# Per-head product of x with y transposed, in bf16

A Trainium2 kernel in Tile, and a series of changes to it. Each change is traced through the code, then its result is given.

The kernel computes `x @ y.T` for 96 batch-head pairs. SP loads `x` and `y` into five rotating `slots`. ScalarE, VectorE and GpSimd cast them to bf16 and lay them out in `keep` and in the zeroed `xbs`, and VectorE transposes 32x32 blocks into `xTs` and `yTs`. TensorE runs a loop of 6 turns that fills the two four-bank PSUM tiles `pms`; ScalarE copies each into a half of a slot, and SP stores the 48 results, while half of the rows of result 41 go a second way through `picked` and `kept`. All of it stands in one critical section, where `emit` and `need` keep tables of writers, readers and semaphore counts and issue the waits by hand; the transfers of slot `i` count on the semaphore `dma{i}`, 16 each.

## The reference

~~~python
import numpy as np
def setup_inputs():
    batch, n_heads, seq_t, seq_s, channels = 8, 12, 512, 512, 64
    return {
        "x": np.random.randn(batch, n_heads, seq_t, channels).astype(np.float32),
        "y": np.random.randn(batch, n_heads, seq_s, channels).astype(np.float32),
    }
def reference(x: np.ndarray, y: np.ndarray) -> np.ndarray:
    return np.einsum('bhtc,bhsc->bhts', x, y).astype(np.float32)
import numpy as _np_drawn
_drawn = setup_inputs
def setup_inputs():
    _np_drawn.random.seed(105514959)
    return _drawn()
~~~

## The kernel

This version passes the check below.

~~~python
from contextlib import ExitStack
import concourse.bass as bass
import concourse.tile as tile
from concourse import bass_utils, mybir
from concourse._compat import with_exitstack
@with_exitstack
def kernel_body(
    ctx: ExitStack,
    tc: tile.TileContext,
    x: bass.AP,
    y: bass.AP,
    out: bass.AP,
):
    nc = tc.nc
    B, H, T, C = x.shape
    _, _, S, _ = y.shape
    P = 128
    G = 16
    Q = P // G
    R = T // Q
    NG = B * H // G
    NH = 2 * NG
    V = G // 4
    K = 8
    E = R // K
    D = 32
    SLOTS = 5
    TURNS = NH // 2
    SPLIT = V * NH - 2 * V + 1
    GROUP = 4
    MANY = 2
    BANKS = MANY * K + 2
    BEHIND = {SPLIT: range(3), SPLIT + 4: range(3, 5)}
    APART = ((32, 4, 0), (33, 4, 8), (52, 11, 16), (53, 11, 38))
    REST = 60
    TURN = 4 * V
    fp32 = mybir.dt.float32
    bf16 = mybir.dt.bfloat16
    u32 = mybir.dt.uint32
    COPY = mybir.ActivationFunctionType.Copy
    assert C == 2 * D and S == T and R == 2 * D and Q * V == D
    xv = x.rearrange("b h t c -> (b h t c)").rearrange("(g p n) -> g p n", p=P, n=R * C)
    yv = y.rearrange("b h t c -> (b h t c)").rearrange("(g p n) -> g p n", p=P, n=R * C)
    ov = out.rearrange("b h t s -> (b h t s)").rearrange(
        "(o u h q n) -> o h q u n", u=2, h=V, q=Q * E, n=K * S
    )
    sb = ctx.enter_context(tc.tile_pool(name="sb", bufs=1))
    ps = ctx.enter_context(tc.tile_pool(name="ps", bufs=1, space=bass.MemoryType.PSUM))
    slots = [sb.tile([P, K * S], fp32, name=f"slot{i}") for i in range(SLOTS)]
    keep = sb.tile([P, (NG - 1) * R * D + (2 * NG - 1) * R // 2 * D], u32, name="keep")
    xks = [
        keep[:, i * R * D:(i + 1) * R * D].bitcast(bf16).rearrange("p (r c) -> p r c", c=C)
        for i in range(NG - 1)
    ]
    y_places = [
        keep[:, (2 * (NG - 1) + i) * R // 2 * D:(2 * (NG - 1) + i + 1) * R // 2 * D]
        for i in range(2 * NG - 1)
    ]
    ybs = [y_places[:NG - 1], y_places[NG - 1:]]
    spare = sb.tile([P, 2, D], fp32, name="spare")
    xbs = [sb.tile([P, K * E * D], u32, name=f"xb{half}") for half in range(2)]
    xTs = [sb.tile([P, K * D * E], u32, name=f"xT{i}") for i in range(2)]
    yTs = [sb.tile([P, D * R // 2], u32, name=f"yT{i}") for i in range(2)]
    pms = [ps.tile([P, 4, S], fp32, name=f"pm{i}") for i in range(2)]
    engines = {"act": nc.scalar, "dve": nc.vector, "pool": nc.gpsimd, "pe": nc.tensor, "sp": nc.sync}
    sems, ticks, known, snaps, writer, readers = {}, {}, {e: {} for e in engines}, {}, {}, {}
    def need(name, points, known_by=None, held=None):
        best = {}
        for p, v in points:
            if known[name].get(p, 0) < v:
                best[p] = max(best.get(p, 0), v)
        for p, v in list(best.items()):
            if any(snaps[q, w].get(p, 0) >= v for q, w in best.items() if q != p):
                del best[p]
        if known_by is not None:
            assert all(p in dict(known_by) and v <= dict(known_by)[p] for p, v in best.items())
        for p, v in best.items():
            if held is not None:
                held.append((p, v))
            elif known_by is None:
                engines[name].wait_ge(sems[p], v)
            known[name][p] = v
            for q, w in snaps[p, v].items():
                known[name][q] = max(known[name].get(q, 0), w)
    lanes = {"act": ("act", *(f"ev{i}" for i in range(TURN))), "dve": ("dve", "tr0", "tr1")}
    def emit(name, make, reads=(), writes=(), dma=None, lane=None, known_by=None, held=None):
        points = [writer[r] for r in (*reads, *writes) if r in writer]
        points += [v for w in writes for v in readers.get(w, ())]
        if name == "pool" and name in ticks:
            points.append((name, ticks[name]))
        need(name, points, known_by, held)
        p, step = (lane or name, 1) if dma is None else (f"dma{dma}", 16)
        if p not in sems:
            sems[p] = tc.alloc_semaphore(p)
        if held is not None:
            held.append(make)
        elif make is not None:
            make().then_inc(sems[p], step)
        at = (p, ticks.get(p, 0) + step)
        ticks[p] = at[1]
        snaps[at] = {**known[name], p: at[1]}
        if dma is None:
            for q in lanes.get(name, (name,)):
                snaps[at][q] = ticks.get(q, 0)
        for r in reads:
            readers.setdefault(r, []).append(at)
        for w in writes:
            writer[w], readers[w] = at, []
    made_slots, loaded, held = [], {}, {}
    in_front = ["dve", "pool", "dve", "act"]
    def copy(name, dst, src, reads, writes):
        emit(
            name,
            lambda: nc.scalar.activation(dst, src, COPY)
            if name == "act"
            else engines[name].tensor_copy(dst, src),
            reads,
            writes,
        )
    def both(i):
        return [("slot", i, 0), ("slot", i, 1)]
    def slot():
        made_slots.append(len(made_slots) % SLOTS)
        return made_slots[-1]
    def load(n):
        i = loaded[n] = slot()
        emit(
            "sp",
            lambda: nc.sync.dma_start(slots[i], (yv if n % 2 else xv)[n // 2]),
            writes=both(i),
            dma=i,
        )
    def compress(n):
        i = loaded.pop(n)
        g = n // 2
        if n % 2 == 0:
            xk = g % (NG - 1)
            dst = xks[xk].rearrange("p r c -> p (r c)")
            copy("act", dst, slots[i], both(i), [("xk", xk)])
            return
        ys = slots[i].rearrange("p (r c) -> p r c", c=C)
        for half in range(2):
            b = g % (NG - 1 + half)
            yv2 = ybs[half][b].bitcast(bf16).rearrange("p (j c w) -> p j w c", j=R // 2, w=2)
            for ch in range(2):
                copy(
                    in_front[2 * half + ch],
                    yv2[ch * 64:(ch + 1) * 64],
                    ys[half * 64:(half + 1) * 64, :, ch * D:(ch + 1) * D].rearrange(
                        "p (j w) c -> p j w c", w=2
                    ),
                    both(i),
                    [("yb", half, b, ch)],
                )
    def mix(i, name, part):
        g, half = divmod(i, 2)
        ch, u = divmod(part, 2)
        lo = half * 64 + u * D
        xk = g % (NG - 1)
        xv2 = xbs[half].bitcast(bf16).rearrange("p (k e c u) -> p k e c u", k=K, e=E, u=2)
        copy(
            name,
            xv2[part * D:(part + 1) * D, :, :, :, u],
            xks[xk][lo:lo + D, :, ch * D:(ch + 1) * D].rearrange("p (e k) c -> p k e c", k=K),
            [("xk", xk)],
            [("xb", half, part)],
        )
    def transposes(i):
        g, half = divmod(i, 2)
        b = g % (NG - 1 + half)
        emit(
            "dve",
            lambda: nc.vector.transpose(
                xTs[half].rearrange("p (k r e) -> p k e r", k=K, e=E),
                xbs[half].rearrange("p (k e c) -> p k e c", k=K, e=E),
            ),
            [("xb", half, part) for part in range(4)],
            [("xT", half)],
        )
        emit(
            "dve",
            lambda: nc.vector.transpose(
                yTs[half].rearrange("p (r j) -> p j r", r=D),
                ybs[half][b].rearrange("p (j c) -> p j c", c=D),
            ),
            [("yb", half, b, ch) for ch in range(2)],
            [("yT", half)],
            lane=f"tr{half}",
        )
    def products(o, k):
        half, pm = o // V % 2, k // 4
        turn, at = divmod(2 * o + pm, TURN)
        emit("pe", None, [("xT", half), ("yT", half)], [("pm", pm)],
             known_by=[(f"ev{(at - 2) % TURN}", turn + 1), (f"tr{half}", turn + 1)])
    def four(j, pm):
        half, h = divmod(j, V)
        xT = xTs[half].bitcast(bf16).rearrange("p (k h m) -> p k h m", k=K, h=V)
        yT = yTs[half].bitcast(bf16)
        for b in range(4):
            last = nc.tensor.matmul(
                pms[pm][:, b, :], xT[:, 4 * pm + b, h, :], yT[:, h * S:(h + 1) * S],
                start=True, stop=True,
            )
        return last
    def all_products():
        with nc.tensor.Fori(1, TURNS + 1, 1) as t:
            for j in range(2 * V):
                if j % V == 0:
                    nc.tensor.wait_ge(sems[f"tr{j // V}"], t)
                for pm in range(2):
                    nc.tensor.wait_ge(sems[f"ev{(2 * j + pm - 2) % TURN}"], t)
                    four(j, pm).then_inc(sems["pe"], 1)
                for o in BEHIND:
                    if o % (2 * V) == j:
                        with nc.tensor.If(t == o // (2 * V) + 1):
                            for step in held[o]:
                                if callable(step):
                                    step().then_inc(sems["pe"], 1)
                                else:
                                    nc.tensor.wait_ge(sems[step[0]], step[1])
    kept = keep[:, :BANKS * S].bitcast(fp32)
    runs = kept[:, :MANY * K * S].rearrange("p (j n) -> p j n", j=MANY)
    picked = keep[:, 3 * NG * R // 2 * D:].bitcast(bf16)[:, :BANKS * 96].rearrange("p (b m) -> p b m", b=BANKS)
    def pick():
        half, h = divmod(SPLIT % (2 * V), V)
        xT = xTs[half].bitcast(bf16).rearrange("p (k h q u) -> p k h q u", k=K, h=V, u=2)[:, :, h, :, 0]
        under = [("yb", 1, b, ch) for b in range(NG - 3, NG - 1) for ch in range(2)]
        for at, (p, many, first) in enumerate(APART):
            emit(
                "dve",
                lambda: nc.vector.tensor_copy(
                    picked[:, :MANY * K, p:p + 4 * many - 3:4].rearrange("p (j k) e -> p j k e", j=MANY),
                    xT[:, :, first:first + MANY * many].rearrange("p k (j e) -> p j k e", j=MANY),
                ),
                [("xT", half)],
                [("picked", at)] + (under if at == 0 else []),
            )
        emit(
            "dve",
            lambda: nc.vector.tensor_copy(
                picked[:, MANY * K:, 32::4].rearrange("p b (r c) -> p b r c", c=4),
                xT[:, :, REST:].rearrange("p (c b) r -> p b r c", b=2),
            ),
            [("xT", half)],
            [("picked", len(APART))],
        )
    def pieces(o):
        half, h = divmod(SPLIT % (2 * V), V)
        yT = yTs[half].bitcast(bf16)
        held[o] = []
        for g in BEHIND[o]:
            pm = (g - BEHIND[o][0]) % 2
            banks = range(g * GROUP, min(BANKS, (g + 1) * GROUP))
            def make(banks=banks, pm=pm):
                for b, bank in enumerate(banks):
                    last = nc.tensor.matmul(
                        pms[pm][:96, b, :], picked[:, bank, :], yT[:, h * S:(h + 1) * S],
                        start=True, stop=True,
                    )
                return last
            emit(
                "pe", make, [("picked", at) for at in range(len(APART) + 1)] + [("yT", half)],
                [("pm", pm)], held=held[o],
            )
            copy(
                "act" if pm else "dve", kept[:96, banks[0] * S:(banks[-1] + 1) * S],
                pms[pm].rearrange("p j s -> p (j s)")[:96, :len(banks) * S],
                [("pm", pm)], [("xk", g)],
            )
        need("pe", [v for pm in range(2) for v in readers[("pm", pm)]], held=held[o])
    def step():
        emit(
            "pool",
            lambda: nc.gpsimd.dma_start(
                spare[0:17:4, :, :D // 2], xv[0, 0:5].rearrange("p (a b c) -> p a b c", a=2, c=D)[:, :, 0, :D // 2]
            ),
            writes=["spare"],
            dma="step",
        )
    def send():
        dst = ov[SPLIT // V, SPLIT % V][:, 0]
        for p, many, first in APART:
            name = "sp" if many == 4 else "pool"
            if first == APART[-1][2]:
                step()
            emit(
                name,
                lambda: engines[name].dma_start(
                    dst[first:first + MANY * many].rearrange("(j e) n -> e j n", j=MANY),
                    runs[p:p + 4 * many - 3:4],
                ),
                reads=[("xk", g) for g in range(NG - 1)],
                dma="corner" if name == "sp" else "side",
            )
        emit(
            "sp",
            lambda: nc.sync.dma_start(
                dst[REST:].rearrange("r (c n) -> (r c) n", c=4), kept[32:93:4, MANY * K * S:]
            ),
            reads=[("xk", g) for g in range(NG - 1)],
            dma="corner",
        )
    def store(o, s):
        i, h = divmod(o, V)
        to, src = ov[i, h], slots[s]
        if o == SPLIT:
            to, src = to[:, 1], src[1::2]
        emit("sp", lambda: nc.sync.dma_start(to, src), reads=both(s), dma=s)
    def result(o, s):
        for k in range(0, K, 4):
            pm = k // 4
            products(o, k)
            emit(
                "act",
                lambda: nc.scalar.activation(
                    slots[s][:, k * S:(k + 4) * S], pms[pm].rearrange("p j s -> p (j s)"), COPY
                ),
                [("pm", pm)],
                [("slot", s, pm)],
                lane=f"ev{(2 * o + pm) % TURN}",
            )
        store(o, s)
    def prepare(i):
        if i < NH:
            transposes(i)
        if i + 1 < NH:
            for part in range(4):
                mix(i + 1, "dve", part)
    with tc.tile_critical():
        for at in (TURN - 2, TURN - 1):
            sems[f"ev{at}"] = tc.alloc_semaphore(f"ev{at}")
            ticks[f"ev{at}"] = 1
            nc.scalar.sem_inc(sems[f"ev{at}"], 1)
        for g in range(SLOTS):
            load(g)
        step()
        for half, name in enumerate(("dve", "pool")):
            emit(
                name,
                lambda: engines[name].memset(xbs[half], 0.0),
                writes=[("xb", half, part) for part in range(4)],
            )
        front = []
        for n in range(2 * NG):
            if n == 11:
                result(3, slot())
            compress(n)
            mix(n // 4, "pool", n % 4)
            if n == 4:
                transposes(0)
            if n < 5:
                load(n + SLOTS)
            elif n in (6, 8):
                load(n // 2 + 7)
            elif n < 10:
                front.append(slot())
            if n > 7 and n < 11:
                result(n - 8, front[n - 8])
            if n == 9:
                transposes(1)
        prepare(2)
        for o in range(V, V * NH):
            result(o, slot())
            if o in BEHIND:
                pieces(o)
            if o == max(BEHIND):
                send()
            if o % V == V - 1:
                prepare(o // V + 2)
            if o == SPLIT - V - 1:
                pick()
        all_products()
        need("pool", [(p, ticks[p]) for p in ("dmaside", "dmastep")])
        need("dve", [("dmacorner", ticks["dmacorner"])])
        for i, name in enumerate(("dve", "dve", "dve", "dve", "act")):
            need(name, [(f"dma{i}", ticks[f"dma{i}"])])
_INS = ['x', 'y']
_OUTS = [((8, 12, 512, 512), 'float32')]
def kernel(**inputs):
    import numpy as _np
    import concourse.bacc as _bacc
    import concourse.tile as _tile
    from concourse import mybir as _mybir
    from concourse.bass_utils import run_bass_kernel_spmd as _run
    nc = _bacc.Bacc("TRN2", target_bir_lowering=False, num_devices=1)
    arrays, args = {}, []
    for name in _INS:
        a = _np.ascontiguousarray(inputs[name])
        if a.dtype.kind in "iu":
            a = a.astype(_np.int64)
        arrays[f"in_{name}_dram"] = a
        args.append(nc.dram_tensor(f"in_{name}_dram", a.shape, _mybir.dt.from_np(a.dtype), kind="ExternalInput").ap())
    for i, (shape, dtype) in enumerate(_OUTS):
        dt = _mybir.dt.from_np(_np.dtype(dtype))
        args.append(nc.dram_tensor(f"out_{i}_dram", shape, dt, kind="ExternalOutput").ap())
    with _tile.TileContext(nc) as tc:
        kernel_body(tc, *args)
    r = _run(nc, [arrays], core_ids=[0])
    got = tuple(r.results[0][f"out_{i}_dram"] for i in range(len(_OUTS)))
    return got[0]
~~~

## The check

Each version is built for the chip and then run in the instruction-level simulator with its race detector on. The run must end, and the outputs must be finite and agree with the reference within bounds. A version can fail by a data race (a PSUM bank conflict among them), a semaphore race, a deadlock, NaN or inf, wrong values, a read of memory that it has not written, or a refusal by the build. The simulator fills memory that was never written with NaN and refuses most reads of bytes that still belong to an earlier tile. Tile gives a tile its slot at its first write; tiles of one tag take their slots in the order in which the code first writes them, while other ready work may be reordered; a deadlock over slots is found when the kernel is built.

## Change 1, to the kernel above

This one passes the check and is taken as given; a later change starts from it.

~~~diff
--- before.py
+++ after.py
@@ -326,7 +326,7 @@
         if i + 1 < NH:
             for part in range(4):
                 mix(i + 1, "dve", part)
-    with tc.tile_critical():
+    with tc.tile_critical() as section:
         for at in (TURN - 2, TURN - 1):
             sems[f"ev{at}"] = tc.alloc_semaphore(f"ev{at}")
             ticks[f"ev{at}"] = 1
~~~

## Change 2, to the kernel above

~~~diff
--- before.py
+++ after.py
@@ -372,8 +372,10 @@
         all_products()
         need("pool", [(p, ticks[p]) for p in ("dmaside", "dmastep")])
         need("dve", [("dmacorner", ticks["dmacorner"])])
-        for i, name in enumerate(("dve", "dve", "dve", "dve", "act")):
-            need(name, [(f"dma{i}", ticks[f"dma{i}"])])
+        need("dve", [(f"dma{s}", ticks[f"dma{s}"]) for s in range(SLOTS) if s != made_slots[-1]])
+    count = nc.gpsimd.alloc_register("count")
+    nc.gpsimd.reg_mov(count, ticks[f"dma{made_slots[-1]}"])
+    nc.gpsimd.wait_ge(sems[f"dma{made_slots[-1]}"], nc.gpsimd.snap(count))
 _INS = ['x', 'y']
 _OUTS = [((8, 12, 512, 512), 'float32')]
 def kernel(**inputs):
~~~

The wait for the last store's slot moves behind the critical section, onto GpSimd with its count in a register, and the other slots are awaited on VectorE. Two things are to be checked: whether the `need("dve", ...)` call covers every transfer of the four other slots, and whether the register move and `wait_ge` stay behind the section in GpSimd's order.

`slot()` is called 60 times, for 12 loads and 48 results, and hands out the five slots in rotation. Each slot gets 12 transfers of 16, so `ticks` ends at 192 for `dma0` to `dma4`, and `made_slots[-1]` is 4. The call on VectorE names `dma0` to `dma3` at 192, their full totals. The four other slots are covered.

`nc.gpsimd.wait_ge` stands outside the section. It reads a register and a semaphore but no tile, so Tile has no access from which to draw an edge to the section, which it schedules as one unit. The register move and the wait are ready from the start, and they go in front of it.

GpSimd then asks for `dma4` at 192 before any of its own work. On SP, `load(6)` into `slots[1]` needs `pool` >= 3, GpSimd's copy in `compress(1)`. On VectorE, `transposes(0)` needs `pool` >= 7, the copy of `mix(0, "pool", 3)`. `pool` stays at 0, SP stops after six loads, and `dma4` stays at 16. The missing 176 come from transfers of that same section, so the circle is closed.

Verdict: it deadlocks.

Result: the version deadlocked.

~~~text
DeadlockException: Deadlock detected!
simulate(): machine quiescent with 18 timeline(s) still parked — deadlock:
  core 0 I-108: parked on SemWait { wait: SyncWait { sync_type: semaphore, id: 109, ant_name: Some("pool"), wait_mode: sem_ge_imm, wait_value: Some(3), wait_reg: None }, receive_overhead_ns: 0 }
  core 0 I-135: parked on SemWait { wait: SyncWait { sync_type: semaphore, id: 109, ant_name: Some("pool"), wait_mode: sem_ge_imm, wait_value: Some(7), wait_reg: None }, receive_overhead_ns: 7 }
  core 0 I-137: parked on DeviceAcquire { device: Engine { engine: DVE, component: WAIT_STAGE }, role: OTHER, parts: DeviceParts { mask: 65535, mode: 0 } }
  core 0 I-141: parked on DeviceAcquire { device: Engine { engine: DVE, component: WAIT_STAGE }, role: OTHER, parts: DeviceParts { mask: 65535, mode: 0 } }
[cut]
~~~

## Change 3, to the kernel above

~~~diff
--- before.py
+++ after.py
@@ -372,8 +372,8 @@
         all_products()
         need("pool", [(p, ticks[p]) for p in ("dmaside", "dmastep")])
         need("dve", [("dmacorner", ticks["dmacorner"])])
-        for i, name in enumerate(("dve", "dve", "dve", "dve", "act")):
-            need(name, [(f"dma{i}", ticks[f"dma{i}"])])
+        need("dve", [(f"dma{s}", ticks[f"dma{s}"]) for s in range(SLOTS) if s != made_slots[-1]])
+    nc.gpsimd.wait_ge(sems[f"dma{made_slots[-1]}"], ticks[f"dma{made_slots[-1]}"])
 _INS = ['x', 'y']
 _OUTS = [((8, 12, 512, 512), 'float32')]
 def kernel(**inputs):
~~~

The wait for the last store's slot moves behind the critical section as a GpSimd `wait_ge` with an immediate count, and the other slots are awaited on VectorE. Two things are to be checked: whether that `wait_ge` stays behind the section's instructions in GpSimd's order, and whether the `need("dve", ...)` call covers every transfer of the four other slots.

The new `wait_ge` follows the `with tc.tile_critical():` block and touches no tile. It names `dma4`, since `made_slots[-1]` is 4, and the immediate count 192, twelve transfers of 16. Tile orders work by the tiles it accesses and takes the section as one unit, so no edge sets this wait behind the section's GpSimd instructions. If it went in front of them, a circle would close.

GpSimd would then hold back its copy in `compress(1)` and the four `mix(0, "pool", ...)` copies into `xbs[0]`. SP cannot refill `slots[1]` with `load(6)` without the first. `transposes(0)` needs the other four, so `tr0` would not be raised, no matmul would start and no result would be stored. `dma4` would have 16 from `load(4)`; the other 176 would lie behind GpSimd's wait. Order and count are both fixed when the `TileContext` is left, where scheduling is done, so the build can already find the wait unmet.

The VectorE call names `dma0` to `dma3` at 192, all twelve transfers of each slot, and is complete. It does not help GpSimd.

Verdict: it deadlocks.

Result: the version deadlocked.

~~~text
DeadlockException: Deadlock detected!
  line 396, in kernel: with _tile.TileContext(nc) as tc:
~~~

## Change 4, to the kernel above

~~~diff
--- before.py
+++ after.py
@@ -370,7 +370,7 @@
             if o == SPLIT - V - 1:
                 pick()
         all_products()
-        need("pool", [(p, ticks[p]) for p in ("dmaside", "dmastep")])
+        need("pool", [("dmaside", ticks["dmaside"])])
         need("dve", [("dmacorner", ticks["dmacorner"])])
         for i, name in enumerate(("dve", "dve", "dve", "dve", "act")):
             need(name, [(f"dma{i}", ticks[f"dma{i}"])])
~~~

The wait at the end of the section on GpSimd now names `dmaside` alone and no longer names `dmastep`. Two things are to be checked: whether the second `step()` transfer into `spare` is known to be complete where the kernel ends, and whether the wait on `dmaside` still covers both stores that `send()` issues from GpSimd.

`step()` runs twice, once after the first five loads and once in `send()` before the entry `(53, 11, 38)`, and each transfer adds 16 to `dmastep`. Through `writes=["spare"]` the second makes GpSimd wait for `dmastep` >= 16, which only the first can raise, so the two writes of `spare` are ordered. No access depends on it: no instruction reads `spare`, nothing else writes it, it is a tile of its own in a `bufs=1` pool, and its source `xv` is an input that is never written.

In `send()` the entries with `many` equal to 11, `(52, 11, 16)` and `(53, 11, 38)`, go out from GpSimd on `dmaside`. Their increments sum to 32, which is `ticks["dmaside"]`. GpSimd has not waited on that semaphore before, so `need` issues the wait for 32. As the Trainium skill states under "DMA: Bandwidth & Descriptors", only the full increment shows that data has landed, and 32 takes both stores in full.

Verdict: it passes the check.

Result: the version passed the check.

## Change 5, to the kernel above

~~~diff
--- before.py
+++ after.py
@@ -319,14 +319,15 @@
                 [("slot", s, pm)],
                 lane=f"ev{(2 * o + pm) % TURN}",
             )
-        store(o, s)
+        if o < V * NH - 1:
+            store(o, s)
     def prepare(i):
         if i < NH:
             transposes(i)
         if i + 1 < NH:
             for part in range(4):
                 mix(i + 1, "dve", part)
-    with tc.tile_critical():
+    with tc.tile_critical(sync_engine=mybir.EngineType.Pool) as work:
         for at in (TURN - 2, TURN - 1):
             sems[f"ev{at}"] = tc.alloc_semaphore(f"ev{at}")
             ticks[f"ev{at}"] = 1
@@ -370,10 +371,19 @@
             if o == SPLIT - V - 1:
                 pick()
         all_products()
-        need("pool", [(p, ticks[p]) for p in ("dmaside", "dmastep")])
-        need("dve", [("dmacorner", ticks["dmacorner"])])
-        for i, name in enumerate(("dve", "dve", "dve", "dve", "act")):
-            need(name, [(f"dma{i}", ticks[f"dma{i}"])])
+    with tc.tile_critical() as rest:
+        need("dve", [(p, ticks[p]) for p in ("dmaside", "dmastep", "dmacorner", *(f"dma{i}" for i in range(SLOTS)))])
+    tc.add_manual_dep(
+        rest, work.name,
+        mybir.DependencyInfo(mybir.DependencyClass.NoSync, mybir.DependencyReason.DATA),
+        reason="the transfers are awaited behind the work",
+    )
+    last = nc.sync.dma_start(ov[NH - 1, V - 1], slots[made_slots[-1]])
+    tc.add_manual_dep(
+        last.ins, rest.name,
+        mybir.DependencyInfo(mybir.DependencyClass.NoSync, mybir.DependencyReason.DATA),
+        reason="the other transfers are awaited while the last store runs",
+    )
 _INS = ['x', 'y']
 _OUTS = [((8, 12, 512, 512), 'float32')]
 def kernel(**inputs):
~~~

The last store leaves the critical section and becomes a DMA that Tile tracks, while a second section awaits the other transfers on VectorE, ordered by two manual dependencies. Two things are to be checked: whether the last store starts only after ScalarE has written both halves of `slots[made_slots[-1]]`, and whether the waits in `rest` run behind `work` and cover every transfer issued there.

`V * NH - 1` is 47, so `result(47, slot())` emits its two activations into `slots[4]` and no store. Both activations lie in the section `work`. The new `nc.sync.dma_start` reads the tile `slots[4]` outside it. Tile tracks this read after write on the tile and treats the section as one unit, so the DMA waits for the section that wrote both halves. The `NoSync` edge to `rest` only adds an order. The destination `ov[NH - 1, V - 1]` is `ov[11, 3]`, which no store in the section writes any more.

The waits in `rest` use semaphores and no tile; the first `add_manual_dep` sets `rest` behind `work`, so VectorE reaches them after its own share of the section. The counts are the section's totals: `dmaside` 32, `dmastep` 32, `dmacorner` 48, `dma0` to `dma3` 192 each, and `dma4` 176, eleven transfers without that of result 47. `need` leaves out only counts that VectorE knows to be reached or that another wait of the same call implies. Every transfer of the section is covered, and the last store is Tile's own to track.

Verdict: it passes the check.

Result: the version passed the check.

## Change 6, on top of change 1

~~~diff
--- before.py
+++ after.py
@@ -372,8 +372,15 @@
         all_products()
         need("pool", [(p, ticks[p]) for p in ("dmaside", "dmastep")])
         need("dve", [("dmacorner", ticks["dmacorner"])])
-        for i, name in enumerate(("dve", "dve", "dve", "dve", "act")):
-            need(name, [(f"dma{i}", ticks[f"dma{i}"])])
+        need("dve", [(f"dma{s}", ticks[f"dma{s}"]) for s in range(SLOTS) if s != made_slots[-1]])
+    count = nc.gpsimd.alloc_register("count")
+    nc.gpsimd.reg_mov(count, ticks[f"dma{made_slots[-1]}"])
+    end = nc.gpsimd.wait_ge(sems[f"dma{made_slots[-1]}"], nc.gpsimd.snap(count))
+    tc.add_manual_dep(
+        end.ins, section.name,
+        mybir.DependencyInfo(mybir.DependencyClass.NoSync, mybir.DependencyReason.DATA),
+        reason="the last store is awaited behind everything else",
+    )
 _INS = ['x', 'y']
 _OUTS = [((8, 12, 512, 512), 'float32')]
 def kernel(**inputs):
~~~

The wait for the last store's slot moves behind the section onto GpSimd, with a register count and a manual dependency on `section`; VectorE awaits the other slots. Two things are to be checked: whether the dependency keeps the wait, with the register move that feeds it, correctly ordered against the section, and whether `need("dve", ...)` covers every transfer of the four other slots.

`section` is the name that the version it starts from binds to the critical section. `add_manual_dep` takes `end.ins` and `section.name`, so the wait gets an edge that sets it behind the section. The edge is `NoSync`, an order without a semaphore; that is enough, since GpSimd's instructions of the section then stand before the wait in GpSimd's own order. The register move has no such edge, and needs none: it precedes the `snap(count)` that feeds the wait, and no other printed line writes `count`, so the value is 192 on either side of the section.

The wait then asks for `dma4` at 192. `slot()` is called 60 times over five slots, twelve transfers of 16 each, and `made_slots[-1]` is 4. All twelve are issued by SP inside the section, and none of them needs an instruction behind GpSimd's wait, so the count arrives.

On VectorE the list runs over slots 0 to 3 with `ticks` at 192 each. Their final stores have not been awaited by VectorE, so `need` issues these waits at the full totals, and the four slots are covered.

Verdict: it passes the check.

Result: the version passed the check.
